# A change to a kernel

A Trainium2 kernel in raw Bass for eight cores. Each change is traced through the code before it is run; then its result is given, and at the end why.

## The inputs

From the reference program:

~~~python
D_MODEL = 1024
BATCH = 8
SEQ = 2048
DEPTH = 1
DEC_BATCH = 128
DEC_SEQ = 4
PAST_LEN = 16384
D_MIX = D_MODEL
D_CONV = D_MIX // 2
D_POOL = D_MIX - D_CONV
POOL_WINDOWS = (2, 4, 8, 16)
N_POOL_GROUPS = len(POOL_WINDOWS)
POOL_GC = D_POOL // N_POOL_GROUPS
POOL_MAX = max(POOL_WINDOWS)
CONV_W = 3
D_IN = 4 * D_CONV + 2 * D_POOL
EPS = 1e-6
def setup_inputs(seed: int = 0) -> dict:
    key = jax.random.key(seed)
    ks = jax.random.split(key, 12)
    f32 = jnp.float32
    x_prompt = jax.random.normal(ks[0], (BATCH, SEQ, D_MODEL), f32)
    x_sample = jax.random.normal(ks[1], (DEC_BATCH, DEC_SEQ, D_MODEL), f32)
    state_conv = jax.random.normal(ks[2], (DEPTH, DEC_BATCH, CONV_W - 1, D_CONV), f32)
    state_pool = jax.random.normal(ks[3], (DEPTH, DEC_BATCH, POOL_MAX - 1, D_POOL), f32)
    norm_g = 1.0 + 0.02 * jax.random.normal(ks[4], (DEPTH, D_MODEL), f32)
    w_in = jax.random.normal(ks[5], (DEPTH, D_MODEL, D_IN), f32) * D_MODEL ** -0.5
    conv_w = jax.random.normal(ks[6], (DEPTH, CONV_W, D_CONV), f32) * CONV_W ** -0.5
    pool_w = jax.random.normal(ks[7], (DEPTH, N_POOL_GROUPS, POOL_GC, POOL_GC), f32) * POOL_GC ** -0.5
    pool_scale = 1.0 + 0.02 * jax.random.normal(ks[8], (DEPTH, D_POOL), f32)
    w_out = jax.random.normal(ks[9], (DEPTH, D_MIX, D_MODEL), f32) * D_MIX ** -0.5
    final_g = 1.0 + 0.02 * jax.random.normal(ks[10], (D_MODEL,), f32)
    return {"x_prompt": x_prompt, "x_sample": x_sample,
            "state_conv": state_conv, "state_pool": state_pool,
            "norm_g": norm_g, "w_in": w_in, "conv_w": conv_w, "pool_w": pool_w,
            "pool_scale": pool_scale, "w_out": w_out, "final_g": final_g}
~~~

## The kernel

This version passes the check below.

~~~python
import contextlib
import numpy as np
import concourse.bass as bass
import concourse.mybir as mybir
from concourse.bass_utils import run_bass_kernel_spmd
F32 = mybir.dt.float32
BF16 = mybir.dt.bfloat16
AF = mybir.ActivationFunctionType
ALU = mybir.AluOpType
N_CORES = 8
D = 1024
NKC = 8
SEQ = 2048
NS = 16
TPOS = 4
EPS = 1e-6
COL_B, COL_C, COL_U, COL_ZA, COL_V, COL_ZB = 0, 512, 1024, 1536, 2048, 2560
COLS = {"b": COL_B, "c": COL_C, "u": COL_U, "za": COL_ZA, "v": COL_V, "zb": COL_ZB}
WINDOWS = (2, 4, 8, 16)
GS_DOWN = (3, 2, 1, 0)
S = 4
NXS = 8
W_PIECES = [[(COL_V + 128 * g, 128)] for g in GS_DOWN] + [[(COL_ZB + 256, 256)], [(COL_ZB, 256)]] + [
    [(COL_U + 128 * j, 128), (COL_C + 128 * j, 128), (COL_ZA + 128 * j, 128), (COL_B + 128 * j, 128)]
    for j in range(4)]
def _w_in_layout():
    off = 0
    table = {}
    rng = []
    for k, subs in enumerate(W_PIECES):
        p0 = off
        for (c0, n) in subs:
            for c in range(c0, c0 + n, 128):
                table[c] = (k, off + (c - c0), n)
            off += NKC * n
        rng.append((p0, off))
    return table, rng, off
W_TABLE, W_RNG, W_TOT = _w_in_layout()
class Count:
    def __init__(self, sem, keys):
        self.sem = sem
        self.keys = list(keys)
        self.number = {k: i + 1 for i, k in enumerate(self.keys)}
        self.raised = 0
    def n(self, key):
        return self.number[key]
    def up(self, key):
        assert self.keys[self.raised] == key, (self.keys[self.raised], key)
        self.raised += 1
        return self.sem
class Steps:
    def __init__(self, sem):
        self.sem = sem
        self.n = 0
    def up(self):
        self.n += 1
        return self.sem
class Engine:
    def __init__(self, e):
        self.e = e
        self.seen = {}
    def wait_ge(self, sem, value):
        if self.seen.get(sem.name, 0) < value:
            self.seen[sem.name] = value
            self.e.wait_ge(sem, value)
def build_program():
    nc = bass.Bass("TRN2", target_bir_lowering=False)
    def din(name, shape):
        return nc.dram_tensor(name, list(shape), F32, kind="ExternalInput")
    def dout(name, shape):
        return nc.dram_tensor(name, list(shape), F32, kind="ExternalOutput")
    xp = din("xp", [SEQ, D]).ap()
    xs_d = din("xs", [NS * TPOS, D]).ap()
    sp_d = din("sp", [128, 4, 15 * NS]).ap()
    ng_d = din("ng", [1, D]).ap()
    fg_d = din("fg", [128, D]).ap()
    win_d = din("w_in", [128, W_TOT]).ap()
    const_d = din("consts", [128, 16 + 8 * NS]).ap()
    pw_d = din("pw", [4, 128, 128]).ap().rearrange("g c d -> c g d")
    wout_d = din("w_out", [128, NKC * D]).ap()
    yp = dout("yp", [SEQ, D]).ap()
    ys_d = dout("ys", [NS * TPOS, D]).ap()
    ncp_d = dout("ncp", [128, 4, 2]).ap()
    npp_d = dout("npp", [128, 4, 15]).ap()
    ncs_d = dout("ncs", [128, 4, 2 * NS]).ap()
    nps_d = dout("nps", [128, 4, 15 * NS]).ap()
    with contextlib.ExitStack() as es:
        def sb(name, shape, dt=F32):
            return es.enter_context(nc.sbuf_tensor(name, list(shape), dt))
        def ps(name, shape, dt=F32):
            return es.enter_context(nc.psum_tensor(name, list(shape), dt))
        def sem(name):
            return es.enter_context(nc.semaphore(name))
        w_in = sb("w_in_bf", [128, W_TOT], BF16)
        w_out = sb("w_out_bf", [128, 2, NKC, 512], BF16)
        pw = sb("pw_bf", [128, 4, 128], BF16)
        gb = sb("gb", [128, D])
        fgb = sb("fgb", [128, D])
        consts = sb("consts_sb", [128, 16 + 8 * NS])
        cw = consts[:, 0:12]
        psc = consts[:, 12:16]
        sc = consts[:, 16:16 + 8 * NS].rearrange("p (j n) -> p j n", j=4)
        ident_bf = sb("ident_bf", [128, 128], BF16)
        invcnt = sb("invcnt", [128, 16])
        neghalf = sb("neghalf", [128, 1])
        ones = sb("ones_row", [1, 128])
        tmpfix = sb("tmpfix", [128, 16])
        xt = [sb(f"xt{i}", [128, D]) for i in range(NXS)]
        xt_s = sb("xt_s", [128, D])
        xsb = [sb(f"xsb{i}", [128, D], BF16) for i in range(2)]
        hT = [sb(f"hT{i}", [128, NKC, 512], BF16) for i in range(2)]
        hT_s = sb("hT_s", [128, NKC, 64], BF16)
        NSUB = 17
        ssx = sb("ssx", [128, NSUB])
        rx = sb("rx", [128, NSUB])
        ssh = sb("ssh", [128, NSUB])
        rh = sb("rh", [128, NSUB])
        sa = [sb(f"sa{i}", [128, 512]) for i in range(2)]
        Ab = [sb(f"A{i}", [128, 512]) for i in range(2)]
        sa_s = sb("sa_s", [128, 64])
        Ab_s = sb("Ab_s", [128, 64])
        cu_ext = sb("cu_ext", [128, 4, 514])
        cu_ext_s = sb("cu_ext_s", [128, 4, 96])
        v_ext = sb("v_ext", [128, 4, 527])
        v_ext_s = sb("v_ext_s", [128, 4, 304])
        sbz = [sb(f"sbz{g}", [128, 512]) for g in range(4)]
        sbz_s = sb("sbz_s", [128, 4, 64])
        wsb = {w: sb(f"s{w}buf", [128, 527]) for w in WINDOWS}
        pooled = [sb(f"pooled{g}", [128, 512], BF16) for g in range(4)]
        pooledS = [sb(f"pooledS{g}", [128, 64], BF16) for g in range(4)]
        mix = sb("mix", [128, NKC, 512], BF16)
        mix_s = sb("mix_s", [128, NKC, 64], BF16)
        junk = sb("junk", [128, D], BF16)
        pT = ps("pT", [128, 1024], BF16)
        pP = [ps(f"pP{i}", [128, 512]) for i in range(4)]
        pW = ps("pW", [128, 512])
        pO = [ps("pO0", [128, 512]), ps("pO1", [128, 512])]
        gain_row = hT[1][0:1, 0:4, :].rearrange("p k t -> p (k t)").bitcast(F32)
        pT3 = pT[:].rearrange("p (k t) -> p k t", k=NKC)
        first_banks = [[pT[:, 0:512], pO[0].bitcast(BF16)[:, 0:512]],
                       [pW.bitcast(BF16)[:, 0:512], pO[1].bitcast(BF16)[:, 0:512]]]
        def first_bank(gs, h):
            return first_banks[gs % 2][h].rearrange("p (k t) -> p k t", k=4)
        def rows(gs):
            return 64 if gs == 16 else 128
        def xtile(gs):
            return xt_s if gs == 16 else xt[gs % NXS]
        def ntok(b):
            return 64 if b == S else 512
        def unit(b):
            return 16 if b == S else 1
        def hT_of(b):
            return hT_s if b == S else hT[b % 2]
        def mix_of(b):
            return mix_s if b == S else mix
        def pooled_of(b, g):
            return pooledS[g] if b == S else pooled[g]
        def cu(b, j, lo, hi):
            return cu_ext_s[:, j, lo:hi] if b == S else cu_ext[:, j, lo:hi]
        def vx(b, g, lo, hi):
            return v_ext_s[:, g, lo:hi] if b == S else v_ext[:, g, lo:hi]
        def v_new(b, g):
            return vx(b, g, 15 * unit(b), 15 * unit(b) + ntok(b))
        def cu_new(b, j):
            return cu(b, j, 2 * unit(b), 2 * unit(b) + ntok(b))
        def sbz_of(b, g):
            return sbz_s[:, g, :] if b == S else sbz[g][:, :]
        def sa_of(b, j):
            return sa_s[:, :] if b == S else sa[j % 2][:, :]
        def A_of(b, j):
            return Ab_s[:, :] if b == S else Ab[j % 2][:, :]
        GROUP = {0: (0, S), 1: (1,), 2: (2,), 3: (3,)}
        CHUNKS = []
        for b in range(4):
            CHUNKS += [(x, "v", g) for x in GROUP[b] for g in GS_DOWN]
            CHUNKS += [(x, "zb", g) for g in GS_DOWN for x in GROUP[b]]
            for j in range(4):
                CHUNKS += [(x, kind, j) for kind in ("u", "c", "za", "b") for x in GROUP[b]]
        PLACE = {c: i for i, c in enumerate(CHUNKS)}
        SUBS = [0, 1, 2, 3, 16] + list(range(4, 16))
        OUTS = [0, 1, 2, 3, 16] + list(range(4, 16))
        UNITS = {0: [(gs, h) for h in range(2) for gs in OUTS[:5]]}
        for b in range(1, 4):
            UNITS[b] = [(gs, h) for gs in range(4 * b, 4 * b + 4) for h in range(2)]
        ALL_UNITS = UNITS[0] + UNITS[1] + UNITS[2] + UNITS[3]
        HALVES = [(gs, h) for gs in range(4) for h in range(2)] + [16] + list(range(4, 16))
        BG = [(x, g) for b in range(4) for x in GROUP[b] for g in GS_DOWN]
        BJ = [(x, j) for b in range(4) for j in range(4) for x in GROUP[b]]
        PB = [(b, g) for b in range(4) for g in GS_DOWN]
        PJ = [(b, j) for b in range(4) for j in range(4)]
        SQ = ["warm"] + [("x", gs) for gs in SUBS[:5]] + [("x", gs) for gs in range(4, 8)]
        SQ += [("h", gs) for gs in OUTS[:5]]
        SQ += [("x", gs) for gs in range(8, 12)] + [("h", gs) for gs in range(4, 8)]
        SQ += [("x", gs) for gs in range(12, 16)] + [("h", gs) for gs in range(8, 16)]
        pe_g = Count(sem("pe_g"), range(2))
        pe_tr = Count(sem("pe_tr"), HALVES)
        pe_ch = Count(sem("pe_ch"), CHUNKS)
        pe_pw = Count(sem("pe_pw"), PB[:4] + [(S, "all")] + PB[4:])
        pe_out = Count(sem("pe_out"), ALL_UNITS)
        a_sq = Count(sem("a_sq"), SQ)
        a_ev = Count(sem("a_ev"), SUBS)
        a_ch = Count(sem("a_ch"), [c for c in CHUNKS if c[1] in ("v", "zb", "u", "za")])
        a_t1 = Count(sem("a_t1"), BJ)
        d_init = Count(sem("d_init"), ["zeros", "halo"])
        d_sc = Count(sem("d_sc"), ["in"])
        d_g = Count(sem("d_g"), [0, 1])
        d_xs = Count(sem("d_xs"), HALVES)
        d_ev = Count(sem("d_ev"), range(4))
        d_ch = Count(sem("d_ch"), [c for c in CHUNKS if c[1] in ("c", "b")])
        d_pl = Count(sem("d_pl"), BG)
        d_vr = Count(sem("d_vr"), PB[:12])
        d_cr = Count(sem("d_cr"), PJ[:12])
        d_yb = Count(sem("d_yb"), BG)
        d_ya = Count(sem("d_ya"), BJ)
        d_th = Count(sem("d_th"), ALL_UNITS)
        d_ty = Count(sem("d_ty"), OUTS)
        d_own = Steps(sem("d_own"))
        p_id = Count(sem("p_id"), ["neghalf", "ones", "bf"])
        p_rx = Count(sem("p_rx"), SUBS)
        p_sum = Count(sem("p_sum"), BG)
        p_rh = Count(sem("p_rh"), OUTS)
        p_own = Steps(sem("p_own"))
        m_x = [sem(f"m_x{i}") for i in range(NXS)]
        m_xs = sem("m_xs")
        m_g = sem("m_g")
        m_fg = sem("m_fg")
        m_const = sem("m_const")
        m_sp = sem("m_sp")
        m_stout = sem("m_stout")
        m_pw = sem("m_pw")
        m_w = [sem(f"m_w{k}") for k in range(len(W_PIECES))]
        m_wo = [sem(f"m_wo{h}") for h in range(2)]
        m_y = [sem(f"m_y{i}") for i in range(NXS)]
        m_ys = sem("m_ys")
        def evac(chunk):
            return a_ch if chunk[1] in ("v", "zb", "u", "za") else d_ch
        def x_landed(gs):
            return (m_xs, 16) if gs == 16 else (m_x[gs % NXS], 16 * (gs // NXS + 1))
        def out_bank(gs, h):
            return pO[h] if OUTS.index(gs) % 2 == 0 else pP[2 + h]
        def last_in_bank(b, h):
            return [gs for gs in OUTS if OUTS.index(gs) % 2 == 1 and (gs // 4 == b or (b == 0 and gs == 16))][-1]
        out_banks = [pO[0], pO[1], pP[2], pP[3]]
        def block_of(gs):
            return 0 if gs == 16 else gs // 4
        def out_place(gs, h):
            return UNITS[block_of(gs)].index((gs, h)) % 4
        def out_bank(gs, h):
            return out_banks[out_place(gs, h)]
        def bank_before(gs, h):
            n = ALL_UNITS.index((gs, h))
            before = [u for u in ALL_UNITS[:n] if out_place(*u) == out_place(gs, h)]
            return before[-1] if before else None
        def last_in_bank(b, k):
            return [u for u in UNITS[b] if out_place(*u) == 2 + k][-1]
        block = es.enter_context(nc.Block())
        @block.tensor
        def _(t):
            pe = Engine(t)
            def spread_gain(i):
                pe.wait_ge(m_g, 16)
                pe.wait_ge(p_id.sem, p_id.n("ones"))
                t.matmul(pP[i][:, :], lhsT=ones[:, :], rhs=gain_row[:, i * 512:(i + 1) * 512], start=True,
                         stop=True).then_inc(pe_g.up(i), 1)
            def keep_busy(n):
                pe.wait_ge(d_init.sem, d_init.n("zeros"))
                for _ in range(n):
                    t.matmul(pP[3][:, :], lhsT=pooled[1][:, 0:128], rhs=pooled[0][:, :], start=True, stop=True)
            def first_transposes(gs):
                pe.wait_ge(p_id.sem, p_id.n("bf"))
                if gs >= 2:
                    pe.wait_ge(a_ev.sem, a_ev.n(gs - 2))
                    pe.wait_ge(d_ev.sem, d_ev.n(gs - 2))
                for h in range(2):
                    pe.wait_ge(d_xs.sem, d_xs.n((gs, h)))
                    for kc in range(4 * h, 4 * h + 4):
                        ins = t.transpose(out=first_bank(gs, h)[:, kc - 4 * h, :], in_=xsb[gs % 2][:, kc * 128:(kc + 1) * 128],
                                          identity=ident_bf[:, :])
                    ins.then_inc(pe_tr.up((gs, h)), 1)
            def transposes(gs, q):
                m = rows(gs)
                pe.wait_ge(d_xs.sem, d_xs.n(gs))
                if gs == 16:
                    pe.wait_ge(d_ev.sem, d_ev.n(2))
                pe.wait_ge(a_ev.sem, a_ev.n(gs) - 1)
                for kc in range(NKC):
                    ins = t.transpose(out=pT3[:, kc, 0:m], in_=xsb[q][0:m, kc * 128:(kc + 1) * 128],
                                      identity=ident_bf[0:m, 0:m])
                ins.then_inc(pe_tr.up(gs), 1)
            def project(b, kind, i):
                c = (b, kind, i)
                place = PLACE[c]
                n = ntok(b)
                bank = pP[place % 4]
                if place >= 4:
                    was = CHUNKS[place - 4]
                    pe.wait_ge(evac(was).sem, evac(was).n(was))
                elif place < 2:
                    pe.wait_ge(d_g.sem, d_g.n(place))
                if kind == "v" and i < 2 and b in (1, 2, 3):
                    pe.wait_ge(d_th.sem, d_th.n(last_in_bank(b - 1, 1 - i)))
                piece, off, width = W_TABLE[COLS[kind] + 128 * i]
                pe.wait_ge(m_w[piece], 16)
                if kind == "v":
                    for gs in ([16] if b == S else range(4 * b, 4 * b + 4)):
                        pe.wait_ge(a_ev.sem, a_ev.n(gs))
                        if gs < 4:
                            pe.wait_ge(d_ev.sem, d_ev.n(gs))
                for kc in range(NKC):
                    ins = t.matmul(bank[:, 0:n], lhsT=w_in[:, off + kc * width:off + kc * width + 128],
                                   rhs=hT_of(b)[:, kc, 0:n], start=(kc == 0), stop=(kc == NKC - 1))
                ins.then_inc(pe_ch.up(c), 1)
            def pool_map(b, g):
                pe.wait_ge(d_pl.sem, d_pl.n((b, g)))
                pe.wait_ge(m_pw, 16)
                if (b, g) != (0, 3):
                    before = (S, 0) if (b, g) == (1, 3) else PB[PB.index((b, g)) - 1]
                    pe.wait_ge(d_yb.sem, d_yb.n(before))
                t.matmul(pW[:, :], lhsT=pw[:, g, :], rhs=pooled[g][:, :], start=True,
                         stop=True).then_inc(pe_pw.up((b, g)), 1)
            def pool_map_sample():
                pe.wait_ge(d_pl.sem, d_pl.n((S, 0)))
                pe.wait_ge(d_yb.sem, d_yb.n((0, 0)))
                for g in GS_DOWN:
                    ins = t.matmul(pW[:, g * 64:(g + 1) * 64], lhsT=pw[:, g, :], rhs=pooledS[g][:, :], start=True,
                                   stop=True)
                ins.then_inc(pe_pw.up((S, "all")), 1)
            def out_matmul(b, gs, h, i):
                m = rows(gs)
                c0 = 0 if gs == 16 else (gs % 4) * 128
                kc = (7, 6, 5, 4, 0, 1, 2, 3)[i]
                if kc >= 4:
                    pe.wait_ge(d_yb.sem, d_yb.n((b, kc - 4)))
                else:
                    pe.wait_ge(d_ya.sem, d_ya.n((b, kc)))
                if i == 0:
                    pe.wait_ge(m_wo[h], 16)
                    before = bank_before(gs, h)
                    if before:
                        pe.wait_ge(d_th.sem, d_th.n(before))
                    else:
                        pe.wait_ge(d_ev.sem, d_ev.n(3))
                    if out_place(gs, h) >= 2:
                        for x in GROUP[block_of(gs)]:
                            pe.wait_ge(a_ch.sem, a_ch.n((x, "za", 3)))
                            pe.wait_ge(d_ch.sem, d_ch.n((x, "b", 3)))
                ins = t.matmul(out_bank(gs, h)[0:m, :], lhsT=mix_of(b)[:, kc, c0:c0 + m], rhs=w_out[:, h, kc, :],
                               start=(i == 0), stop=(i == 7))
                if i == 7:
                    ins.then_inc(pe_out.up((gs, h)), 1)
            def project_out(gs, h):
                for i in range(8):
                    out_matmul(S if gs == 16 else gs // 4, gs, h, i)
            def project_out_first(b):
                for gs, h in UNITS[b][:2]:
                    for i in range(7):
                        out_matmul(b, gs, h, i)
                for gs, h in UNITS[b][:2]:
                    out_matmul(b, gs, h, 7)
            keep_busy(5)
            spread_gain(0)
            spread_gain(1)
            keep_busy(4)
            first_transposes(0)
            keep_busy(3)
            first_transposes(1)
            keep_busy(4)
            first_transposes(2)
            keep_busy(4)
            first_transposes(3)
            for g in GS_DOWN:
                project(0, "v", g)
                if g == 1:
                    transposes(16, 0)
            for g in GS_DOWN:
                project(S, "v", g)
            for g in GS_DOWN:
                project(0, "zb", g)
                project(S, "zb", g)
            for j in range(4):
                project(0, "u", j)
                project(S, "u", j)
                pool_map(0, 3 - j)
                for kind in ("c", "za", "b"):
                    project(0, kind, j)
                    project(S, kind, j)
            project_out_first(0)
            pool_map_sample()
            transposes(4, 1)
            project_out(2, 0)
            transposes(5, 0)
            project_out(3, 0)
            project_out(16, 0)
            project_out(0, 1)
            project_out(1, 1)
            transposes(6, 1)
            project_out(2, 1)
            transposes(7, 0)
            project_out(3, 1)
            project_out(16, 1)
            for b in range(1, 4):
                for g in GS_DOWN:
                    project(b, "v", g)
                for g in GS_DOWN:
                    project(b, "zb", g)
                for j in range(4):
                    project(b, "u", j)
                    pool_map(b, 3 - j)
                    for kind in ("c", "za", "b"):
                        project(b, kind, j)
                    if b < 3:
                        transposes(4 * b + 4 + j, (j + 1) % 2)
                project_out_first(b)
                for gs, h in UNITS[b][2:]:
                    project_out(gs, h)
        @block.scalar
        def _(t):
            act = Engine(t)
            def square(kind, gs):
                m = rows(gs)
                if kind == "x":
                    act.wait_ge(*x_landed(gs))
                else:
                    act.wait_ge(d_th.sem, d_th.n((gs, 1)))
                act.wait_ge(a_sq.sem, a_sq.n((kind, gs)) - 1)
                src = xtile(gs)
                dst = ssx if kind == "x" else ssh
                t.activation(out=junk[0:m, :], in_=src[0:m, :], func=AF.Square,
                             accum_out=dst[0:m, gs:gs + 1]).then_inc(a_sq.up((kind, gs)), 1)
            def first_evacuate(gs):
                act.wait_ge(pe_tr.sem, pe_tr.n((gs, 0)))
                t.activation(out=hT[0][:, 0:4, gs * 128:(gs + 1) * 128], in_=first_bank(gs, 0),
                             func=AF.Copy).then_inc(a_ev.up(gs), 1)
            def evacuate(gs):
                m = rows(gs)
                act.wait_ge(pe_tr.sem, pe_tr.n(gs))
                c0 = 0 if gs == 16 else (gs % 4) * 128
                dst = hT_of(S if gs == 16 else gs // 4)
                t.activation(out=dst[:, :, c0:c0 + m], in_=pT3[:, :, 0:m],
                             func=AF.Copy).then_inc(a_ev.up(gs), 1)
            def bank_of(c):
                return pP[PLACE[c] % 4][:, 0:ntok(c[0])]
            def take_v(b, g):
                c = (b, "v", g)
                act.wait_ge(pe_ch.sem, pe_ch.n(c))
                if b == 0:
                    act.wait_ge(d_init.sem, d_init.n("halo"))
                elif b != S:
                    act.wait_ge(d_vr.sem, d_vr.n((b - 1, g)))
                t.activation(out=v_new(b, g), in_=bank_of(c), func=AF.Copy).then_inc(a_ch.up(c), 1)
            def take_zb(b, g):
                c = (b, "zb", g)
                act.wait_ge(pe_ch.sem, pe_ch.n(c))
                if b not in (0, S):
                    act.wait_ge(d_yb.sem, d_yb.n((b - 1, g)))
                t.activation(out=sbz_of(b, g), in_=bank_of(c), func=AF.Silu).then_inc(a_ch.up(c), 1)
            def take_u(b, j):
                c = (b, "u", j)
                act.wait_ge(pe_ch.sem, pe_ch.n(c))
                if b == 0:
                    act.wait_ge(d_init.sem, d_init.n("halo"))
                elif b != S:
                    act.wait_ge(d_cr.sem, d_cr.n((b - 1, j)))
                t.activation(out=cu_new(b, j), in_=bank_of(c), func=AF.Copy).then_inc(a_ch.up(c), 1)
            def sa_A_free(b, j):
                if b == S:
                    return (S, j - 1) if j > 0 else None
                if j >= 2:
                    return (b, j - 2)
                return (b - 1, j + 2) if b > 0 else None
            def take_za(b, j):
                c = (b, "za", j)
                act.wait_ge(pe_ch.sem, pe_ch.n(c))
                if sa_A_free(b, j):
                    act.wait_ge(d_ya.sem, d_ya.n(sa_A_free(b, j)))
                t.activation(out=sa_of(b, j), in_=bank_of(c), func=AF.Silu).then_inc(a_ch.up(c), 1)
            def first_tap(b, j):
                act.wait_ge(d_ch.sem, d_ch.n((b, "c", j)))
                act.wait_ge(m_const, 16)
                if b == S:
                    act.wait_ge(d_sc.sem, d_sc.n("in"))
                if sa_A_free(b, j):
                    act.wait_ge(d_ya.sem, d_ya.n(sa_A_free(b, j)))
                t.activation(out=A_of(b, j), in_=cu(b, j, 0, ntok(b)), func=AF.Copy,
                             scale=cw[:, 3 * j:3 * j + 1]).then_inc(a_t1.up((b, j)), 1)
            act.wait_ge(p_id.sem, p_id.n("neghalf"))
            t.activation(out=junk[:, 0:1], in_=neghalf[:, 0:1], func=AF.Silu).then_inc(a_sq.up("warm"), 1)
            square("x", 0)
            square("x", 1)
            square("x", 2)
            first_evacuate(0)
            square("x", 3)
            first_evacuate(1)
            first_evacuate(2)
            first_evacuate(3)
            square("x", 16)
            for g in GS_DOWN:
                take_v(0, g)
                if g == 1:
                    evacuate(16)
            for g in GS_DOWN:
                take_v(S, g)
            for g in GS_DOWN:
                take_zb(0, g)
                take_zb(S, g)
            for j in range(4):
                take_u(0, j)
                take_u(S, j)
                first_tap(0, j)
                first_tap(S, j)
                take_za(0, j)
                take_za(S, j)
                if j == 2:
                    square("x", 4)
                    square("x", 5)
                elif j == 3:
                    square("x", 6)
            evacuate(4)
            square("x", 7)
            evacuate(5)
            square("h", 0)
            square("h", 1)
            evacuate(6)
            square("h", 2)
            evacuate(7)
            square("h", 3)
            square("h", 16)
            for b in range(1, 4):
                for g in GS_DOWN:
                    take_v(b, g)
                for g in GS_DOWN:
                    take_zb(b, g)
                    if b < 3 and g in (3, 1):
                        square("x", 4 * b + 4 + (0 if g == 3 else 1))
                for j in range(4):
                    take_u(b, j)
                    first_tap(b, j)
                    take_za(b, j)
                    if b < 3 and j < 2:
                        square("x", 4 * b + 6 + j)
                    if b < 3:
                        evacuate(4 * b + 4 + j)
                for s in range(4):
                    square("h", 4 * b + s)
        @block.vector
        def _(t):
            dve = Engine(t)
            def normalise(gs, q):
                m = rows(gs)
                dve.wait_ge(p_rx.sem, p_rx.n(gs))
                dve.wait_ge(pe_tr.sem, pe_tr.n((2, 1) if gs == 16 else (3, 1) if gs == 4 else 16 if gs == 5 else gs - 2))
                t.scalar_tensor_tensor(out=xsb[q][0:m, :], in0=xtile(gs)[0:m, :], scalar=rx[0:m, gs:gs + 1],
                                       in1=gb[0:m, :], op0=ALU.mult, op1=ALU.mult).then_inc(d_xs.up(gs), 1)
            def first_normalise(gs):
                dve.wait_ge(p_rx.sem, p_rx.n(gs))
                dve.wait_ge(d_g.sem, d_g.n(1))
                if gs >= 2:
                    dve.wait_ge(pe_tr.sem, pe_tr.n((gs - 2, 1)))
                for h in range(2):
                    cs = slice(h * 512, (h + 1) * 512)
                    t.scalar_tensor_tensor(out=xsb[gs % 2][:, cs], in0=xt[gs][:, cs], scalar=rx[:, gs:gs + 1],
                                           in1=gb[:, cs], op0=ALU.mult,
                                           op1=ALU.mult).then_inc(d_xs.up((gs, h)), 1)
            def first_evacuate(gs):
                dve.wait_ge(pe_tr.sem, pe_tr.n((gs, 1)))
                t.tensor_copy(out=hT[0][:, 4:8, gs * 128:(gs + 1) * 128],
                              in_=first_bank(gs, 1)).then_inc(d_ev.up(gs), 1)
            def pool_diff(b, g):
                w = WINDOWS[g]
                u = unit(b)
                dve.wait_ge(p_sum.sem, p_sum.n((b, g)))
                first = t.scalar_tensor_tensor(
                    out=pooled_of(b, g)[:, :], in0=wsb[w][:, 15 * u:15 * u + ntok(b)], scalar=1.0 / w,
                    in1=v_new(b, g), op0=ALU.mult, op1=ALU.subtract)
                if b != 0:
                    first.then_inc(d_pl.up((b, g)), 1)
                else:
                    first.then_inc(d_own.up(), 1)
                    dve.wait_ge(d_own.sem, d_own.n)
                    n = w - 1
                    t.tensor_tensor(out=tmpfix[:, 0:n], in0=wsb[w][:, 15:15 + n], in1=invcnt[:, 0:n],
                                    op=ALU.mult).then_inc(d_own.up(), 1)
                    dve.wait_ge(d_own.sem, d_own.n)
                    t.tensor_tensor(out=pooled[g][:, 0:n], in0=tmpfix[:, 0:n], in1=v_ext[:, g, 15:15 + n],
                                    op=ALU.subtract).then_inc(d_pl.up((b, g)), 1)
                if b < 3:
                    dve.wait_ge(d_pl.sem, d_pl.n((b, g)))
                    t.tensor_copy(out=v_ext[:, g, 0:15], in_=v_ext[:, g, 512:527]).then_inc(d_vr.up((b, g)), 1)
            def pool_out(b, g, bank, key):
                dve.wait_ge(pe_pw.sem, pe_pw.n(key))
                dve.wait_ge(a_ch.sem, a_ch.n((b, "zb", g)))
                dve.wait_ge(m_const, 16)
                t.scalar_tensor_tensor(out=mix_of(b)[:, 4 + g, :], in0=bank, scalar=psc[:, g:g + 1],
                                       in1=sbz_of(b, g), op0=ALU.mult, op1=ALU.mult).then_inc(d_yb.up((b, g)), 1)
            def bank_of(c):
                return pP[PLACE[c] % 4][:, 0:ntok(c[0])]
            def times_c(b, j):
                c = (b, "c", j)
                dve.wait_ge(pe_ch.sem, pe_ch.n(c))
                dve.wait_ge(a_ch.sem, a_ch.n((b, "u", j)))
                t.tensor_tensor(out=cu_new(b, j), in0=bank_of(c), in1=cu_new(b, j),
                                op=ALU.mult).then_inc(d_ch.up(c), 1)
            def conv(b, j):
                c = (b, "b", j)
                u = unit(b)
                n = ntok(b)
                A = A_of(b, j)
                dve.wait_ge(a_t1.sem, a_t1.n((b, j)))
                if b == S:
                    dve.wait_ge(d_sc.sem, d_sc.n("in"))
                t.scalar_tensor_tensor(out=A, in0=cu(b, j, u, u + n), scalar=cw[:, 3 * j + 1:3 * j + 2], in1=A,
                                       op0=ALU.mult, op1=ALU.add).then_inc(d_own.up(), 1)
                dve.wait_ge(d_own.sem, d_own.n)
                t.scalar_tensor_tensor(out=A, in0=cu(b, j, 2 * u, 2 * u + n), scalar=cw[:, 3 * j + 2:3 * j + 3],
                                       in1=A, op0=ALU.mult, op1=ALU.add).then_inc(d_own.up(), 1)
                dve.wait_ge(pe_ch.sem, pe_ch.n(c))
                dve.wait_ge(a_ch.sem, a_ch.n((b, "za", j)))
                t.tensor_tensor(out=sa_of(b, j), in0=bank_of(c), in1=sa_of(b, j),
                                op=ALU.mult).then_inc(d_ch.up(c), 1)
                dve.wait_ge(d_own.sem, d_own.n)
                dve.wait_ge(d_ch.sem, d_ch.n(c))
                t.tensor_tensor(out=mix_of(b)[:, j, :], in0=A, in1=sa_of(b, j),
                                op=ALU.mult).then_inc(d_ya.up((b, j)), 1)
                if b < 3:
                    t.tensor_copy(out=cu_ext[:, j, 0:2], in_=cu_ext[:, j, 512:514]).then_inc(d_cr.up((b, j)), 1)
            def residual(gs, h):
                m = rows(gs)
                x = xtile(gs)[0:m, h * 512:(h + 1) * 512]
                dve.wait_ge(pe_out.sem, pe_out.n((gs, h)))
                t.tensor_tensor(out=x, in0=out_bank(gs, h)[0:m, :], in1=x, op=ALU.add).then_inc(d_th.up((gs, h)), 1)
            def out_norm(gs):
                m = rows(gs)
                dve.wait_ge(p_rh.sem, p_rh.n(gs))
                dve.wait_ge(m_fg, 16)
                dve.wait_ge(a_sq.sem, a_sq.n(("h", gs)))
                t.scalar_tensor_tensor(out=xtile(gs)[0:m, :], in0=xtile(gs)[0:m, :], scalar=rh[0:m, gs:gs + 1],
                                       in1=fgb[0:m, :], op0=ALU.mult, op1=ALU.mult).then_inc(d_ty.up(gs), 1)
            t.memset(pooled[1][:, 0:128], 0.0)
            t.memset(pooled[0][:, :], 0.0).then_inc(d_init.up("zeros"), 1)
            t.memset(v_ext[:, :, 0:15], 0.0)
            t.memset(cu_ext[:, :, 0:2], 0.0)
            for i in range(16):
                ins = t.memset(invcnt[:, i:i + 1], 1.0 / (i + 1))
            ins.then_inc(d_init.up("halo"), 1)
            for i in range(2):
                dve.wait_ge(pe_g.sem, pe_g.n(i))
                t.tensor_copy(out=gb[:, i * 512:(i + 1) * 512], in_=pP[i][:, :]).then_inc(d_g.up(i), 1)
            first_normalise(0)
            for gs in range(3):
                first_normalise(gs + 1)
                first_evacuate(gs)
            first_evacuate(3)
            normalise(16, 0)
            dve.wait_ge(m_const, 16)
            t.tensor_copy(out=cu_ext_s[:, :, 0:2 * NS], in_=sc).then_inc(d_sc.up("in"), 1)
            for g in GS_DOWN:
                pool_diff(0, g)
            for j in range(4):
                pool_out(0, 3 - j, pW[:, :], (0, 3 - j))
                times_c(0, j)
                times_c(S, j)
                conv(0, j)
                conv(S, j)
                if j == 2:
                    for g in GS_DOWN:
                        pool_diff(S, g)
            normalise(4, 1)
            normalise(5, 0)
            residual(0, 0)
            residual(1, 0)
            for g in GS_DOWN:
                pool_out(S, g, pW[:, g * 64:(g + 1) * 64], (S, "all"))
            residual(2, 0)
            normalise(6, 1)
            residual(3, 0)
            normalise(7, 0)
            residual(16, 0)
            residual(0, 1)
            residual(1, 1)
            out_norm(0)
            residual(2, 1)
            out_norm(1)
            residual(3, 1)
            out_norm(2)
            residual(16, 1)
            out_norm(3)
            out_norm(16)
            for b in range(1, 4):
                for g in GS_DOWN:
                    pool_diff(b, g)
                if b < 3:
                    normalise(4 * b + 4, 1)
                for j in range(4):
                    pool_out(b, 3 - j, pW[:, :], (b, 3 - j))
                    times_c(b, j)
                    conv(b, j)
                    if b < 3 and j < 3:
                        normalise(4 * b + 5 + j, j % 2)
                for s in range(4):
                    residual(4 * b + s, 0)
                    residual(4 * b + s, 1)
                    if s > 0:
                        out_norm(4 * b + s - 1)
                out_norm(4 * b + 3)
        @block.gpsimd
        def _(t):
            pool = Engine(t)
            def w_piece(k):
                lo, hi = W_RNG[k]
                t.dma_start(out=w_in[:, lo:hi], in_=win_d[:, lo:hi]).then_inc(m_w[k], 16)
            def w_out_half(h):
                t.dma_start(out=w_out[:, h, :, :].rearrange("p k c -> p (k c)"),
                            in_=wout_d[:, h * NKC * 512:(h + 1) * NKC * 512]).then_inc(m_wo[h], 16)
            def rstd(kind, gs):
                m = rows(gs)
                src, dst, done = (ssx, rx, p_rx) if kind == "x" else (ssh, rh, p_rh)
                pool.wait_ge(a_sq.sem, a_sq.n((kind, gs)))
                t.tensor_scalar(out=dst[0:m, gs:gs + 1], in0=src[0:m, gs:gs + 1], scalar1=1.0 / D, scalar2=EPS,
                                op0=ALU.mult, op1=ALU.add).then_inc(p_own.up(), 1)
                pool.wait_ge(p_own.sem, p_own.n)
                t.tensor_tensor(out=dst[0:m, gs:gs + 1], in0=dst[0:m, gs:gs + 1], in1=neghalf[0:m, :],
                                op=ALU.pow).then_inc(done.up(gs), 1)
            def window_sums(b, g):
                w = WINDOWS[g]
                u = unit(b)
                need = {w: 15}
                ww = w
                while ww > 2:
                    need[ww // 2] = need[ww] - ww // 2
                    ww //= 2
                hi = 15 * u + ntok(b)
                pool.wait_ge(a_ch.sem, a_ch.n((b, "v", g)))
                if b == S:
                    pool.wait_ge(m_sp, 16)
                for ww in sorted(need):
                    lo = need[ww] * u
                    sh = ww // 2
                    last = BG.index((b, g))
                    used = [k for k in BG[:last] if WINDOWS[k[1]] == ww]
                    if used:
                        pool.wait_ge(d_pl.sem, d_pl.n(used[-1]))
                    if p_own.n:
                        pool.wait_ge(p_own.sem, p_own.n)
                    if last:
                        pool.wait_ge(p_sum.sem, last)
                    if ww == 2:
                        in0, in1 = vx(b, g, lo, hi), vx(b, g, lo - u, hi - u)
                    else:
                        in0, in1 = wsb[sh][:, lo:hi], wsb[sh][:, lo - sh * u:hi - sh * u]
                    ins = t.tensor_tensor(out=wsb[ww][:, lo:hi], in0=in0, in1=in1, op=ALU.add)
                    ins.then_inc(p_sum.up((b, g)) if ww == w else p_own.up(), 1)
            t.memset(neghalf[:], -0.5).then_inc(p_id.up("neghalf"), 1)
            t.memset(ones[:], 1.0).then_inc(p_id.up("ones"), 1)
            t.memset(ident_bf[:], 0.0).then_inc(p_own.up(), 1)
            pool.wait_ge(p_own.sem, p_own.n)
            t.affine_select(out=ident_bf[:], in_=ident_bf[:], compare_op=ALU.not_equal, fill=1.0, base=0,
                            pattern=[[-1, 128]], channel_multiplier=1).then_inc(p_id.up("bf"), 1)
            pool.wait_ge(p_id.sem, p_id.n("neghalf"))
            rstd("x", 0)
            w_piece(0)
            rstd("x", 1)
            w_piece(1)
            rstd("x", 2)
            w_piece(2)
            w_piece(3)
            rstd("x", 3)
            w_piece(4)
            w_piece(5)
            w_piece(6)
            t.dma_start(out=pw[:], in_=pw_d).then_inc(m_pw, 16)
            rstd("x", 16)
            w_piece(7)
            w_piece(8)
            w_piece(9)
            for g in GS_DOWN:
                window_sums(0, g)
            w_out_half(0)
            w_out_half(1)
            for g in GS_DOWN:
                window_sums(S, g)
            for gs in range(4, 8):
                rstd("x", gs)
            for gs in OUTS[:5]:
                rstd("h", gs)
            for b in range(1, 4):
                for g in GS_DOWN:
                    window_sums(b, g)
                if b < 3:
                    for s in range(4):
                        rstd("x", 4 * b + 4 + s)
                for s in range(4):
                    rstd("h", 4 * b + s)
        @block.sync
        def _(t):
            sp = Engine(t)
            def load_x(gs):
                if gs == 16:
                    t.dma_start(out=xt_s[0:64, :], in_=xs_d[:, :]).then_inc(m_xs, 16)
                    return
                if gs >= NXS:
                    sp.wait_ge(m_y[gs % NXS], 16)
                t.dma_start(out=xt[gs % NXS][:, :], in_=xp[gs * 128:(gs + 1) * 128, :]).then_inc(m_x[gs % NXS], 16)
            def store_y(gs):
                m = rows(gs)
                sp.wait_ge(d_ty.sem, d_ty.n(gs))
                dst = ys_d[:, :] if gs == 16 else yp[gs * 128:(gs + 1) * 128, :]
                t.dma_start(out=dst, in_=xtile(gs)[0:m, :]).then_inc(m_ys if gs == 16 else m_y[gs % NXS], 16)
            t.dma_start(out=gain_row, in_=ng_d).then_inc(m_g, 16)
            for gs in (0, 1, 2, 3, 16):
                load_x(gs)
            t.dma_start(out=consts[:], in_=const_d).then_inc(m_const, 16)
            t.dma_start(out=v_ext_s[:, :, 0:240], in_=sp_d).then_inc(m_sp, 16)
            sp.wait_ge(m_w[6], 16)
            load_x(4)
            load_x(5)
            sp.wait_ge(m_w[7], 16)
            load_x(6)
            load_x(7)
            t.dma_start(out=fgb[:], in_=fg_d).then_inc(m_fg, 16)
            store_y(0)
            store_y(1)
            load_x(8)
            store_y(2)
            load_x(9)
            store_y(3)
            load_x(10)
            store_y(16)
            load_x(11)
            sp.wait_ge(a_ch.sem, a_ch.n((S, "v", 0)))
            sp.wait_ge(m_sp, 16)
            t.dma_start(out=nps_d, in_=v_ext_s[:, :, 64:304]).then_inc(m_stout, 16)
            sp.wait_ge(d_ch.sem, d_ch.n((S, "c", 3)))
            t.dma_start(out=ncs_d, in_=cu_ext_s[:, :, 64:96]).then_inc(m_stout, 16)
            store_y(4)
            store_y(5)
            load_x(12)
            store_y(6)
            load_x(13)
            store_y(7)
            load_x(14)
            load_x(15)
            for gs in range(8, 12):
                store_y(gs)
            sp.wait_ge(a_ch.sem, a_ch.n((3, "v", 0)))
            t.dma_start(out=npp_d, in_=v_ext[:, :, 512:527]).then_inc(m_stout, 16)
            sp.wait_ge(d_ch.sem, d_ch.n((3, "c", 3)))
            t.dma_start(out=ncp_d, in_=cu_ext[:, :, 512:514]).then_inc(m_stout, 16)
            for gs in range(12, 16):
                store_y(gs)
            sp.wait_ge(m_stout, 16 * 4)
            sp.wait_ge(m_ys, 16)
            for k in range(NXS):
                sp.wait_ge(m_y[k], 16 * 2)
            t.nop()
    return nc
_NC_CACHE = {}
def _piece_major(w, pieces):
    outs = []
    for subs in pieces:
        for (c0, n) in subs:
            outs.append(w[:, c0:c0 + n].reshape(NKC, 128, n).transpose(1, 0, 2).reshape(128, NKC * n))
    return np.ascontiguousarray(np.concatenate(outs, axis=1))
def kernel(x_prompt, x_sample, state_conv, state_pool, norm_g, w_in, conv_w, pool_w, pool_scale, w_out, final_g):
    f = np.float32
    x_prompt = np.asarray(x_prompt, f); x_sample = np.asarray(x_sample, f)
    state_conv = np.asarray(state_conv, f); state_pool = np.asarray(state_pool, f)
    w_in2 = _piece_major(np.asarray(w_in, f)[0], W_PIECES)
    w_out2 = _piece_major(np.asarray(w_out, f)[0], [[(0, 512)], [(512, 512)]])
    ng = np.ascontiguousarray(np.asarray(norm_g, f)[0].reshape(1, D))
    fg = np.ascontiguousarray(np.broadcast_to(np.asarray(final_g, f), (128, D)))
    cw = np.ascontiguousarray(np.asarray(conv_w, f)[0].T.reshape(4, 128, 3).transpose(1, 0, 2).reshape(128, 12))
    psc = np.ascontiguousarray(np.asarray(pool_scale, f)[0].reshape(4, 128).T)
    pw = np.ascontiguousarray(np.asarray(pool_w, f)[0])
    if "nc" not in _NC_CACHE:
        _NC_CACHE["nc"] = build_program()
    nc = _NC_CACHE["nc"]
    in_maps = []
    for c in range(N_CORES):
        sl = slice(NS * c, NS * (c + 1))
        in_maps.append({
            "xp": np.ascontiguousarray(x_prompt[c]),
            "xs": np.ascontiguousarray(x_sample[sl].transpose(1, 0, 2).reshape(NS * TPOS, D)),
            "consts": np.ascontiguousarray(np.concatenate(
                [cw, psc, state_conv[0, sl].reshape(NS, 2, 4, 128).transpose(3, 2, 1, 0).reshape(128, 8 * NS)], axis=1)),
            "sp": np.ascontiguousarray(state_pool[0, sl].reshape(NS, 15, 4, 128).transpose(3, 2, 1, 0).reshape(128, 4, 15 * NS)),
            "ng": ng, "fg": fg, "w_in": w_in2, "pw": pw, "w_out": w_out2,
        })
    res = run_bass_kernel_spmd(nc, in_maps, core_ids=list(range(N_CORES)))
    R = res.results
    y_prompt = np.stack([R[c]["yp"] for c in range(N_CORES)], axis=0).astype(f)
    y_sample = np.concatenate(
        [R[c]["ys"].reshape(TPOS, NS, D).transpose(1, 0, 2) for c in range(N_CORES)], axis=0).astype(f)
    ncp = np.stack([R[c]["ncp"].transpose(2, 1, 0).reshape(2, 512) for c in range(N_CORES)], axis=0)[None].astype(f)
    npp = np.stack([R[c]["npp"].transpose(2, 1, 0).reshape(15, 512) for c in range(N_CORES)], axis=0)[None].astype(f)
    ncs = np.concatenate([R[c]["ncs"].reshape(128, 4, 2, NS).transpose(3, 2, 1, 0).reshape(NS, 2, 512)
                          for c in range(N_CORES)], axis=0)[None].astype(f)
    nps = np.concatenate([R[c]["nps"].reshape(128, 4, 15, NS).transpose(3, 2, 1, 0).reshape(NS, 15, 512)
                          for c in range(N_CORES)], axis=0)[None].astype(f)
    return (y_prompt, y_sample, ncp, npp, ncs, nps)
~~~

## The check

Each version is built for the chip and then run in the instruction-level simulator with its race detector on. The run must end, and the outputs must be finite and agree with the reference within bounds. A version can fail by a data race, a semaphore race, a deadlock, NaN or inf, wrong values, a read of memory that it has not written, or a refusal by the build. The simulator fills memory that was never written with NaN and refuses most reads of bytes that still belong to an earlier tile.

## Change 1, to the kernel above

~~~diff
--- before.py
+++ after.py
@@ -198,12 +198,12 @@
         pe_pw = Count(sem("pe_pw"), PB[:4] + [(S, "all")] + PB[4:])
         pe_out = Count(sem("pe_out"), ALL_UNITS)
         a_sq = Count(sem("a_sq"), SQ)
+        a_g = Count(sem("a_g"), [0, 1])
         a_ev = Count(sem("a_ev"), SUBS)
         a_ch = Count(sem("a_ch"), [c for c in CHUNKS if c[1] in ("v", "zb", "u", "za")])
         a_t1 = Count(sem("a_t1"), BJ)
         d_init = Count(sem("d_init"), ["zeros", "halo"])
         d_sc = Count(sem("d_sc"), ["in"])
-        d_g = Count(sem("d_g"), [0, 1])
         d_xs = Count(sem("d_xs"), HALVES)
         d_ev = Count(sem("d_ev"), range(4))
         d_ch = Count(sem("d_ch"), [c for c in CHUNKS if c[1] in ("c", "b")])
@@ -295,8 +295,6 @@
                 if place >= 4:
                     was = CHUNKS[place - 4]
                     pe.wait_ge(evac(was).sem, evac(was).n(was))
-                elif place < 2:
-                    pe.wait_ge(d_g.sem, d_g.n(place))
                 if kind == "v" and i < 2 and b in (1, 2, 3):
                     pe.wait_ge(d_th.sem, d_th.n(last_in_bank(b - 1, 1 - i)))
                 piece, off, width = W_TABLE[COLS[kind] + 128 * i]
@@ -310,6 +308,20 @@
                     ins = t.matmul(bank[:, 0:n], lhsT=w_in[:, off + kc * width:off + kc * width + 128],
                                    rhs=hT_of(b)[:, kc, 0:n], start=(kc == 0), stop=(kc == NKC - 1))
                 ins.then_inc(pe_ch.up(c), 1)
+            def first_columns(g, h):
+                c = (0, "v", g)
+                piece, off, width = W_TABLE[COL_V + 128 * g]
+                pe.wait_ge(m_w[piece], 16)
+                pe.wait_ge(a_g.sem, a_g.n(PLACE[c]))
+                pe.wait_ge(d_xs.sem, d_xs.n((0, 1)))
+                pe.wait_ge(a_ev.sem, a_ev.n(2 * h + 1))
+                pe.wait_ge(d_ev.sem, d_ev.n(2 * h + 1))
+                cs = slice(256 * h, 256 * h + 256)
+                for kc in range(NKC):
+                    ins = t.matmul(pP[PLACE[c]][:, cs], lhsT=w_in[:, off + kc * width:off + kc * width + 128],
+                                   rhs=hT[0][:, kc, cs], start=(kc == 0), stop=(kc == NKC - 1))
+                if h == 1:
+                    ins.then_inc(pe_ch.up(c), 1)
             def pool_map(b, g):
                 pe.wait_ge(d_pl.sem, d_pl.n((b, g)))
                 pe.wait_ge(m_pw, 16)
@@ -365,10 +377,13 @@
             keep_busy(3)
             first_transposes(1)
             keep_busy(4)
+            first_columns(3, 0)
+            first_columns(2, 0)
             first_transposes(2)
-            keep_busy(4)
             first_transposes(3)
-            for g in GS_DOWN:
+            first_columns(3, 1)
+            first_columns(2, 1)
+            for g in (1, 0):
                 project(0, "v", g)
                 if g == 1:
                     transposes(16, 0)
@@ -427,6 +442,11 @@
                 dst = ssx if kind == "x" else ssh
                 t.activation(out=junk[0:m, :], in_=src[0:m, :], func=AF.Square,
                              accum_out=dst[0:m, gs:gs + 1]).then_inc(a_sq.up((kind, gs)), 1)
+            def take_gain(i):
+                act.wait_ge(pe_g.sem, pe_g.n(i))
+                if i == 1:
+                    act.wait_ge(d_xs.sem, d_xs.n((0, 1)))
+                t.activation(out=gb[:, i * 512:(i + 1) * 512], in_=pP[i][:, :], func=AF.Copy).then_inc(a_g.up(i), 1)
             def first_evacuate(gs):
                 act.wait_ge(pe_tr.sem, pe_tr.n((gs, 0)))
                 t.activation(out=hT[0][:, 0:4, gs * 128:(gs + 1) * 128], in_=first_bank(gs, 0),
@@ -486,7 +506,9 @@
             act.wait_ge(p_id.sem, p_id.n("neghalf"))
             t.activation(out=junk[:, 0:1], in_=neghalf[:, 0:1], func=AF.Silu).then_inc(a_sq.up("warm"), 1)
             square("x", 0)
+            take_gain(0)
             square("x", 1)
+            take_gain(1)
             square("x", 2)
             first_evacuate(0)
             square("x", 3)
@@ -553,13 +575,16 @@
                                        in1=gb[0:m, :], op0=ALU.mult, op1=ALU.mult).then_inc(d_xs.up(gs), 1)
             def first_normalise(gs):
                 dve.wait_ge(p_rx.sem, p_rx.n(gs))
-                dve.wait_ge(d_g.sem, d_g.n(1))
                 if gs >= 2:
                     dve.wait_ge(pe_tr.sem, pe_tr.n((gs - 2, 1)))
                 for h in range(2):
                     cs = slice(h * 512, (h + 1) * 512)
+                    if (gs, h) == (0, 1):
+                        dve.wait_ge(pe_g.sem, pe_g.n(h))
+                    else:
+                        dve.wait_ge(a_g.sem, a_g.n(h))
                     t.scalar_tensor_tensor(out=xsb[gs % 2][:, cs], in0=xt[gs][:, cs], scalar=rx[:, gs:gs + 1],
-                                           in1=gb[:, cs], op0=ALU.mult,
+                                           in1=pP[1][:, :] if (gs, h) == (0, 1) else gb[:, cs], op0=ALU.mult,
                                            op1=ALU.mult).then_inc(d_xs.up((gs, h)), 1)
             def first_evacuate(gs):
                 dve.wait_ge(pe_tr.sem, pe_tr.n((gs, 1)))
@@ -642,9 +667,6 @@
             for i in range(16):
                 ins = t.memset(invcnt[:, i:i + 1], 1.0 / (i + 1))
             ins.then_inc(d_init.up("halo"), 1)
-            for i in range(2):
-                dve.wait_ge(pe_g.sem, pe_g.n(i))
-                t.tensor_copy(out=gb[:, i * 512:(i + 1) * 512], in_=pP[i][:, :]).then_inc(d_g.up(i), 1)
             first_normalise(0)
             for gs in range(3):
                 first_normalise(gs + 1)
@@ -756,8 +778,9 @@
             t.affine_select(out=ident_bf[:], in_=ident_bf[:], compare_op=ALU.not_equal, fill=1.0, base=0,
                             pattern=[[-1, 128]], channel_multiplier=1).then_inc(p_id.up("bf"), 1)
             pool.wait_ge(p_id.sem, p_id.n("neghalf"))
+            pool.wait_ge(*x_landed(0))
+            w_piece(0)
             rstd("x", 0)
-            w_piece(0)
             rstd("x", 1)
             w_piece(1)
             rstd("x", 2)
@@ -806,14 +829,17 @@
                 dst = ys_d[:, :] if gs == 16 else yp[gs * 128:(gs + 1) * 128, :]
                 t.dma_start(out=dst, in_=xtile(gs)[0:m, :]).then_inc(m_ys if gs == 16 else m_y[gs % NXS], 16)
             t.dma_start(out=gain_row, in_=ng_d).then_inc(m_g, 16)
-            for gs in (0, 1, 2, 3, 16):
+            for gs in range(4):
                 load_x(gs)
+            sp.wait_ge(m_w[0], 16)
+            load_x(16)
             t.dma_start(out=consts[:], in_=const_d).then_inc(m_const, 16)
+            sp.wait_ge(m_w[3], 16)
             t.dma_start(out=v_ext_s[:, :, 0:240], in_=sp_d).then_inc(m_sp, 16)
-            sp.wait_ge(m_w[6], 16)
+            sp.wait_ge(m_w[7], 16)
             load_x(4)
             load_x(5)
-            sp.wait_ge(m_w[7], 16)
+            sp.wait_ge(m_w[8], 16)
             load_x(6)
             load_x(7)
             t.dma_start(out=fgb[:], in_=fg_d).then_inc(m_fg, 16)
~~~

### Trace

1. The hunks in order.
 - Semaphores: `a_g` added with keys 0, 1; `d_g` removed.
 - `project`: the `d_g` wait for places 0 and 1 goes.
 - `first_columns(g, h)`: new; writes pP[0] or pP[1], 256 columns at a time, from hT[0] and w_in pieces 0 and 1.
 - PE order: h=0 halves for g=3, 2 precede `first_transposes(2)`; one `keep_busy(4)` goes; the h=1 halves follow `first_transposes(3)`; `project` covers g = 1, 0.
 - ACT: `take_gain(i)` copies pP[i] to gb, after squares 0 and 1.
 - DVE: `first_normalise` waits per half; (0,1) reads pP[1] directly; the gb copy loop goes.
 - Pool: waits on m_x[0], issues w_piece(0) before rstd x0.
 - SP: xs load after m_w[0], sp_d after m_w[3], x4 and x5 after m_w[7], x6 and x7 after m_w[8].

2. Names. `d_g` occurred in its declaration, `project`, `first_normalise` and the copy loop; all four are removed. `project` is now called with places 2 and 3 and from 4 up, so nobody needs the lost branch. `x_landed` sits in the enclosing function and returns `(m_x[0], 16)` for gs 0. `pe_ch.up` asserts order: `first_columns(3, 1)` raises (0,v,3), then (0,v,2), then `project` raises (0,v,1) and (0,v,0), matching CHUNKS. The `pe_tr` order stays 0, 1, 2, 3, 16. Closed.

3. Does every reader of gb see written bytes? ACT writes gb[0:512] with a_g=1 and gb[512:1024] with a_g=2. Normalise(0), h=0, waits a_g≥1. Normalise(0), h=1, waits pe_g≥2 and takes `pP[1][:, :]`, which is exactly gain columns 512 to 1023. Normalise(1) has h=0 already covered and waits a_g≥2 at h=1. All later `normalise` calls are on the same DVE stream after that wait, and gb is not rewritten. Closed.

4. Is the PSUM operand legal? in0 is fp32 SBUF, the scalar is SBUF, in1 is fp32 PSUM, out is bf16 SBUF. The Trainium skill's PSUM page allows a VectorE instruction one tensor input from PSUM, and this has one. Its narrow-write warning concerns PSUM outputs, and the output is SBUF. Both SBUF tensors start at partition 0. The ACT copy reads PSUM and writes SBUF fp32. Legal.

5. Can DVE and ACT both read pP[1] at once? The same page counts reads against reads as collisions. `take_gain(1)` has `act.wait_ge(d_xs.sem, d_xs.n((0, 1)))`, value 2, raised by the DVE reader itself. So the ACT read follows. For pP[0], only ACT reads, after pe_g≥1, while PE may write pP[1] or pP[3], which are other banks. Closed.

6. Can PE overwrite a gain bank early? `first_columns(3, 0)` waits `a_g.n(0)`=1, for pP[0]. `first_columns(2, 0)` waits `a_g.n(1)`=2, for pP[1], and d_xs≥2 covers the DVE read too. `keep_busy` uses pP[3] on the same engine. Closed.

7. Half chunks in one bank. `first_columns(3, 0)` runs kc 0 to 7 over columns 0:256, start then stop. The h=1 call later starts again in the same bank and quadrants. Does its start destroy the first half? The first_mm matmul clears the written bits across the 2 KiB bank, not the data; the first half has no matmul left to accumulate. Columns 0:256 keep finished sums, and `take_v` reads all 512 after pe_ch, raised only at h=1. No reader touches pP[0] or pP[1] between. The transposes in between go to pT, pO[0], pW and pO[1]. Closed.

8. hT[0] inputs. For h=0, columns 0:256 are token tiles 0 and 1. `a_ev.n(1)`=2 covers kc 0 to 3 and `d_ev.n(1)`=2 covers kc 4 to 7. For h=1 both values are 4, covering tiles 2 and 3. Evacuations of tile 2 may run while h=0 reads, but they write columns 256 up: disjoint bytes. Weights: g=3 is piece 0, g=2 is piece 1, width 128, each awaited through `m_w[piece]`. Closed.

9. Is there a cycle at startup? PE does the gains, then transposes tile 0, needing d_xs 1 and 2. DVE normalise(0) needs rstd x0 (ACT square 0 and Pool), a_g 1 and pe_g 2. ACT `take_gain(0)` follows square 0 and needs only pe_g. Square 1 needs x1. `take_gain(1)` needs d_xs 2, whose producers need nothing later on ACT. Then normalise(1) needs rstd x1 and a_g 2.
 PE transposes tile 1 and blocks in `first_columns(3, 0)` for a_ev 2 and d_ev 2. ACT then does square 2, evacuate 0, square 3, evacuate 1; its needs are x2, x3 and pe_tr for tiles 0 and 1, already raised. DVE does evacuate 0, normalise(2), evacuate 1; normalise(2) needs rstd x2, which needs square 2, plus `pe_tr.n((0, 1))`. None needs transposes of tile 2. So PE is released, then transposes 2 and 3 proceed, with normalise(3) needing rstd x3, which needs square 3, plus `pe_tr.n((1, 1))`. No cycle.

10. DMA gating. Pool waits for x0, loaded by SP without a wait; w_piece(0) then satisfies SP's m_w[0]. Pieces 1 to 3 need rstd x0, x1 and x2 only, and x1 to x3 are loaded before SP's first wait. So m_w[3] arrives without consts or sp_d. m_w[7] follows rstd x16, which needs xs, issued right after m_w[0]; w_piece(8) follows 7 directly. x4 to x7 are first needed by ACT at j == 2 of block 0, by which point no Pool instruction before w_piece(8) depends on them. Pool's later `window_sums(S, g)` waits for m_sp, already issued. Consumers keep their waits: m_xs in `square`, m_const in `first_tap` and the cu_ext_s copy, m_sp in `window_sums`. Closed.

11. Could the new wait on m_x[0]≥16 be met by another increment? The second comes from load_x(8), which SP issues after m_y[0] reaches 16, following out_norm(0), following Pool's `rstd("h", 0)`. That is after Pool's wait. The m_w semaphores have one increment each; a_g is raised by ACT alone, and the ScalarE queue is strict FIFO. Closed.

12. Did removed instructions order anything else? PE's d_g wait ordered it after gb reads of pP, now done by a_g and d_xs. The pooled zeros read by `keep_busy` are overwritten by `pool_diff` only after PE → pe_ch → ACT → a_ch → Pool → p_sum. The invcnt memset reaches its DVE reader through the halo wait in `take_v` and that same chain. gain_row in hT[1] is overwritten by ACT `evacuate(4)`, after ACT has itself waited for pe_g 2. `first_transposes(2)` still waits a_ev and d_ev of tile 0 for its banks. No hole.

13. Forecast: no fault was found. The riskiest new access is the shared read of pP[1] by DVE and ACT followed by the early matmul; `act.wait_ge(d_xs.sem, d_xs.n((0, 1)))` and `pe.wait_ge(a_g.sem, a_g.n(PLACE[c]))` close it. The two-part bank is safe because each half finishes its accumulation before the next start. The version should pass.

Verdict before the run: it passes the check (chance of passing: 95 in 100).

### Result

The version passed the check. It also gave the right result on a Trainium2 chip.

## Why change 1 passed

A near version failed with a data race:

~~~text
PsumBankConflict: PSUM bank conflict (core 0): DVE READ(pP0) and the earlier Activation READ(pP0) both use PSUM bank 1, partitions 0-31, and nothing orders them: the earlier instruction is Activation instruction #3 and engine DVE is only synchronized with Activation instructions through #2.
Prior Instruction I-1727 : ACT Activation out=[dt.float32@gb_set:[[1024, 128], [1, 512]]] in=[dt.float32@pP0_set:[[512, 128], [1, 512]], 0, 1, 0] func=ActivationFunctionType.Copy  update:S[a_g]++1
[cut]
~~~

From that version to this one:

~~~diff
--- before.py
+++ after.py
@@ -445,4 +445,6 @@
             def take_gain(i):
                 act.wait_ge(pe_g.sem, pe_g.n(i))
+                if i == 1:
+                    act.wait_ge(d_xs.sem, d_xs.n((0, 1)))
                 t.activation(out=gb[:, i * 512:(i + 1) * 512], in_=pP[i][:, :], func=AF.Copy).then_inc(a_g.up(i), 1)
             def first_evacuate(gs):
@@ -578,10 +580,10 @@
                 for h in range(2):
                     cs = slice(h * 512, (h + 1) * 512)
-                    if gs == 0:
+                    if (gs, h) == (0, 1):
                         dve.wait_ge(pe_g.sem, pe_g.n(h))
                     else:
                         dve.wait_ge(a_g.sem, a_g.n(h))
                     t.scalar_tensor_tensor(out=xsb[gs % 2][:, cs], in0=xt[gs][:, cs], scalar=rx[:, gs:gs + 1],
-                                           in1=pP[h][:, :] if gs == 0 else gb[:, cs], op0=ALU.mult,
+                                           in1=pP[1][:, :] if (gs, h) == (0, 1) else gb[:, cs], op0=ALU.mult,
                                            op1=ALU.mult).then_inc(d_xs.up((gs, h)), 1)
             def first_evacuate(gs):
~~~

The place most likely to break is pP[1], from which both VectorE and ScalarE now read the gain. `first_normalise(0)` at h=1 takes `in1=pP[1][:, :]` once pe_g reaches 2, and `take_gain(1)` copies the same bank into gb. The Trainium skill's PSUM page says two engines on one bank and quadrant collide even when both only read. `act.wait_ge(d_xs.sem, d_xs.n((0, 1)))` holds the copy until the VectorE read has completed, and the copy then raises a_g to 2, which `first_columns(2, 0)` awaits before it overwrites the bank.

pP[0] needs no such wait, because only ScalarE reads the gain there: tile 0, h=0 waits `a_g.n(0)` and reads gb.

The near version chose `pP[h][:, :] if gs == 0`, so VectorE read pP0 as well, after waits on p_rx and pe_g, neither of which follows `take_gain(0)`. The message names that pair: the VectorE read of pP0 and the earlier Activation read that updates a_g, instruction #3, while VectorE was synchronized with Activation only through #2. Those two reads share bank 1 with nothing between them. The near version's `take_gain` also lacked the d_xs wait, so its pP1 pair was likely open too; the printed message does not show that.

The trace in hindsight. The forecast was right. Step 5 decided it: it counted read against read as a collision, found the d_xs wait at value 2 for pP[1], and found ScalarE the only gain reader of pP[0]. Step 6 closed the overwrite with a_g 1 and 2. Step 7 closed the two starts in one bank: the bits are cleared, the data stays, and the first half has no matmul left to add. One sentence of step 8 is false, though harmless: evacuations of tile 2 cannot run while the h=0 matmuls read, because they wait for the transposes of tile 2, which TensorE runs after both h=0 calls. The other steps hold. The result settles the startup order of steps 9 and 10: the run ended in the simulator, and the chip gave the right result.

To carry over. When a change lets a second engine read a PSUM bank directly, check that a semaphore orders that read against every other engine's access to the same bank and quadrant, reads included.
